# A change to a kernel

A Trainium2 kernel in raw Bass. Each change is traced through the code before it is run; then its result is given, and at the end why.

## The inputs

From the reference program:

~~~python
D_MODEL = 1024
BATCH = 1
SEQ = 512
DEPTH = 1
BRANCH_WIDTH = D_MODEL
N_BRANCH = 3
EPS = 1e-6
NEG_INF = -1e30
FORCED = 1e4
LRU_WIDTH = BRANCH_WIDTH
LRU_BLOCKS = 8
LRU_BLOCK = LRU_WIDTH // LRU_BLOCKS
CONV_WIDTH = 4
LRU_C = 8.0
NSA_HEADS = 16
NSA_KV_HEADS = 4
NSA_GROUP = NSA_HEADS // NSA_KV_HEADS
NSA_HEAD_DIM = BRANCH_WIDTH // NSA_HEADS
NSA_WIDTH = NSA_HEADS * NSA_HEAD_DIM
CMP_BLOCK = 32
CMP_STRIDE = 16
CMP_HIDDEN = 256
SLC_BLOCK = 64
SLC_TOP_N = 8
SLC_Q_BLOCK = 64
WINDOW = 256
Q_BLOCK = 128
GLA_HEADS = 4
GLA_KEY_WIDTH = D_MODEL // 2
GLA_VALUE_WIDTH = BRANCH_WIDTH
GLA_DK = GLA_KEY_WIDTH // GLA_HEADS
GLA_DV = GLA_VALUE_WIDTH // GLA_HEADS
GLA_GATE_RANK = 16
GLA_TAU = 16.0
GLA_CHUNK = 32
REL_BUCKETS = 32
REL_MAX_EXACT = 16
REL_MAX_DIST = 128
D_FF = -(-8 * D_MODEL // (3 * 256)) * 256
IN_WIDTH = sum(IN_SIZES)
DEPTH_2 = 2
N_MIXERS = 2
SSD_D_INNER = 2 * D_MODEL
SSD_HEAD_DIM = 64
SSD_N_HEADS = SSD_D_INNER // SSD_HEAD_DIM
SSD_N_GROUPS = 4
def setup_inputs(seed=0):
    out = dict(first_inputs(seed))
    for name, value in second_inputs(seed + 1).items():
        if name != "x":
            out[name + "_2"] = value
    return out
def setup_inputs(seed=0):
    import zlib
    import numpy as np
    out = dict(_drawn_inputs(seed))
    spreads = {}
    factors = {'lru_b_gates': 8.0,
     'ssd_conv_b_2': 8.0,
     'ssd_d_2': 8.0,
     'ssd_norm_w_2': 8.0,
     'moe_b_router_group_2': 8.0,
     'moe_b_router_expert_2': 7.078}
    for name, (base, spread) in spreads.items():
        noise = np.random.default_rng([zlib.crc32(name.encode()), seed]).standard_normal(out[name].shape)
        drawn = base * np.exp(spread * noise) if base else spread * noise
        out[name] = jnp.asarray(drawn.astype(out[name].dtype))
    for name, factor in factors.items():
        out[name] = (out[name] * factor).astype(out[name].dtype)
    return out
~~~

## The kernel

This version passes the check below. Parts that the changes do not touch are left out, as marked.

~~~python
from contextlib import ExitStack, contextmanager
import numpy as np
import concourse.bass as bass
from concourse import mybir
from concourse.bass import ds
F32 = mybir.dt.float32
F32R = mybir.dt.float32r
I32 = mybir.dt.int32
U32 = mybir.dt.uint32
ALU = mybir.AluOpType
ACT = mybir.ActivationFunctionType
AX = mybir.AxisListType.X
P = 128
S = 512
TT = S // P
D = 1024
KD = D // P
EPS = 1e-6
NEG = -1e30
C_LRU_X, C_LRU_G, C_Q, C_KV = 0, 1024, 2048, 3072
# ... lines 21 to 29 left out
CW = 256
class Settle:
    def __init__(self, eng, sem, base=0):
        self.eng, self.sem, self.base, self.n = eng, sem, base, 0
# ... lines 34 to 49 left out
    K.ident = nc.alloc_sbuf_tensor("ident", [P, P], F32)
    K.vec = nc.alloc_sbuf_tensor("vec", [P, 2, P], F32)
    rows = nc.alloc_sbuf_tensor("vec_rows", [P, 2, P], F32)
# ... lines 53 to 56 left out
    K.col = {}
# ... lines 58 to 71 left out
        def _(pool):
            nc.gpsimd.memset(rows[:, :, :], 0.0).then_inc(zeroed, 1)
            nc.gpsimd.memset(K.ident[:, :], 0.0).then_inc(ident_set, 1)
            pool.wait_ge(ident_set, 1)
            nc.gpsimd.affine_select(out=K.ident[:, :], in_=K.ident[:, :], compare_op=ALU.not_equal, fill=1.0,
                                    base=0, pattern=[[-1, P]], channel_multiplier=1).then_inc(ident_set, 1)
        @block.tensor
        def _(pe):
            pe.wait_ge(ident_set, 2)
            pe.wait_ge(loaded, 16 * n_loads)
            for half in range(2):
                nc.tensor.transpose(K.bank[half][:, 0:P], rows[:, half, :], K.ident[:, :]).then_inc(turned, 1)
        @block.vector
        def _(dve):
            for half in range(2):
                dve.wait_ge(turned, half + 1)
                nc.vector.tensor_copy(K.vec[:, half, :], K.bank[half][:, 0:P]).then_inc(copied, 1)
def vcol(K, name, i=0, n=1):
    half, at = K.col[name]
    return K.vec[:, half, at + i:at + i + n]
def rms_scale(nc, K, src, dst, width=D):
# ... lines 93 to 113 left out
def to_channels(nc, K, src, dst, n, scale=None, residues=False):
# ... lines 115 to 127 left out
        def _(act):
            for k in range(n):
                act.wait_ge(turned, k + 1)
                s = 1.0 if scale is None else scale(k)
                out = (dst.hi if pair else dst)[:, k, 0:S]
                nc.scalar.activation(by_token(out), by_tile(K.bank[k % 8][:, :]), ACT.Copy, scale=s).then_inc(rounded if pair else copied, 1)
        @block.vector
        def _(dve):
            for k in range(n if pair else 0):
                dve.wait_ge(rounded, k + 1)
                s = 1.0 if scale is None else scale(k)
                nc.vector.scalar_tensor_tensor(out=by_token(dst.lo[:, k, 0:S]), in0=by_tile(K.bank[k % 8][:, :]), scalar=s,
                                               in1=by_token(dst.hi[:, k, 0:S].bitcast(F32)), op0=ALU.mult, op1=ALU.subtract).then_inc(copied, 1)
class Pair:
    def __init__(self, mem, nc, name, shape):
        self.hi, self.lo = (mem.enter_context(nc.sbuf_tensor(f"{name}_{part}", shape, F32R)) for part in ("hi", "lo"))
TERMS = (("hi", "hi"), ("hi", "lo"), ("lo", "hi"))
def product(nc, out, a, b, kt, first=0, total=None):
    total = kt if total is None else total
    for k in range(first, first + kt):
        for n, (pa, pb) in enumerate(TERMS):
            last = nc.tensor.matmul(out, a(pa, k), b(pb, k), start=(k == 0 and n == 0), stop=(k == total - 1 and n == len(TERMS) - 1))
    return last
def narrow_product(nc, out, w, x):
    for k in range(KD):
        for n, part in enumerate((x.hi, x.lo)):
            last = nc.tensor.matmul(out, w[:, k, :], part[:, k, :].bitcast(F32), start=(k == 0 and n == 0), stop=(k == KD - 1 and n == 1))
    return last
def part_of(pair, part):
    return pair.hi if part == "hi" else pair.lo
# ... lines 158 to 160 left out
        def _(act):
            for k in range(n):
                nc.scalar.activation(pair.hi[:, k, :], src[:, k, :], ACT.Copy).then_inc(rounded, 1)
        @block.vector
        def _(dve):
            for k in range(n):
                dve.wait_ge(rounded, k + 1)
                nc.vector.tensor_tensor(pair.lo[:, k, :], src[:, k, :], pair.hi[:, k, :].bitcast(F32), ALU.subtract).then_inc(is_split, 1)
# ... lines 169 to 174 left out
        raw = mem.enter_context(nc.sbuf_tensor(f"raw_{nc.next_id()}", [P, 2, kt, CW], F32))
        cut = Pair(mem, nc, f"cut_{nc.next_id()}", [P, 2, kt, CW])
# ... lines 177 to 189 left out
            def _(dve):
                with dve.Fori(0, chunks // 2) as i:
                    for s in range(2):
                        dve.wait_ge(w_loaded[s], i * 16 + 16)
                        dve.wait_ge(products, (i * 2 + s + 1) * tiles)
                        split_weights(nc, dve, raw[:, s], cut.hi[:, s], cut.lo[:, s], w_rounded, i * 2 + s + 1).then_inc(w_split, 1)
# ... lines 196 to 206 left out
            def _(act):
                act.sem_inc(bank_free, 2 * tiles)
                with act.Fori(0, chunks // 2) as i:
                    for b in range(2 * tiles):
                        act.wait_ge(products, (i + 1) * 2 * tiles + b + 1)
                        evacuate(K.bank[b], b % tiles, i * 2 + b // tiles).then_inc(bank_free, 1)
def project_channels(nc, K, w, kt, x, chunks, column, evacuate):
    tiles = CW // P
    def multiply(bank, weights, m):
        return product(nc, bank[:, :], lambda part, k: weights(part)[:, k, m * P:(m + 1) * P], lambda part, k: part_of(x, part)[:, k, :], kt)
    project(nc, K, w, kt, x, chunks, column, tiles, multiply, lambda bank, m, c: evacuate(bank[:, :], c * tiles + m))
def project_tokens(nc, K, w, kt, x, chunks, column, evacuate, rows=lambda t: slice(t * P, (t + 1) * P)):
    def multiply(bank, weights, t):
        return product(nc, bank[:, 0:CW], lambda part, k: part_of(x, part)[:, k, rows(t)], lambda part, k: weights(part)[:, k, :], kt)
    project(nc, K, w, kt, x, chunks, column, TT, multiply, lambda bank, t, c: evacuate(bank[:, 0:CW], t, c))
def project_model(nc, K, w, kt, x, o):
    SLOTS = 3
    with ExitStack() as mem:
        raw = mem.enter_context(nc.sbuf_tensor(f"raw_{nc.next_id()}", [P, SLOTS, D], F32))
        cut = Pair(mem, nc, f"cut_{nc.next_id()}", [P, SLOTS, D])
        with stage(nc, *[f"w_loaded{s}" for s in range(SLOTS)], "w_rounded", "w_split", "products", "done", "kept") as (block, sems):
            w_loaded, (w_rounded, w_split, products, done, kept) = sems[:SLOTS], sems[SLOTS:]
            @block.sync
            def _(sp):
                for k in range(kt):
                    if k >= SLOTS:
                        sp.wait_ge(w_split, k - SLOTS + 1)
                    sp.dma_start(raw[:, k % SLOTS, :], w[k * P:(k + 1) * P, :]).then_inc(w_loaded[k % SLOTS], 16)
# ... lines 235 to 257 left out
            def _(act):
                for b in range(8):
                    act.wait_ge(done, b + 1)
                    nc.scalar.activation(o[:, b // 2, (b % 2) * 512:(b % 2 + 1) * 512], K.bank[b][:, :], ACT.Copy).then_inc(kept, 1)
def lru(nc, K, A, y):
    with ExitStack() as mem:
        sb = lambda n, s: mem.enter_context(nc.sbuf_tensor(n, s, F32))
# ... lines 265 to 272 left out
        wg = sb("lru_wg", [P, 2 * KD, P])
# ... lines 274 to 277 left out
            def _(sp):
                sp.dma_start(wg[:, :, :], A.lru_w_gates[0].rearrange("k n c e -> c (k n) e")).then_inc(wg_loaded, 16)
# ... lines 280 to 347 left out
GW = 640
N_CMP = 31
HD = 64
def rel_bias(nc, K, A):
    K.bias_rows = nc.dram_tensor("bias_rows", (16, GW), F32, kind="Internal").ap()
    oh_dram = nc.inline_tensor(rel_bias_constants(), name="bucket_onehot").ap()
    with ExitStack() as mem:
        sb = lambda n, s: mem.enter_context(nc.sbuf_tensor(n, s, F32))
        oh, table, rows = sb("bucket_oh", [33, GW]), sb("rel_table33", [33, 16]), sb("bias_sb", [16, GW])
        with stage(nc, "loaded", "set", "products", "copied", "stored") as (block, (loaded, is_set, products, copied, stored)):
            @block.vector
            def _(dve):
                nc.vector.memset(table[:, :], 1.0).then_inc(is_set, 1)
# ... lines 361 to 369 left out
            def _(pe):
                pe.wait_ge(loaded, 32)
                for b, (lo, hi) in enumerate(((0, S), (S, GW))):
                    nc.tensor.matmul(K.bank[b][0:16, 0:hi - lo], table[:, :], oh[:, lo:hi], start=True, stop=True).then_inc(products, 1)
            @block.scalar
            def _(act):
                for b, (lo, hi) in enumerate(((0, S), (S, GW))):
                    act.wait_ge(products, b + 1)
                    nc.scalar.activation(rows[:, lo:hi], K.bank[b][0:16, 0:hi - lo], ACT.Copy).then_inc(copied, 1)
# ... lines 379 to 389 left out
            def _(sp):
                for a in range(2):
                    sp.dma_start(pos_rows[:, a * HD:(a + 1) * HD], A.cmp_pos[0, kind]).then_inc(loaded, 16)
                for a in range(2):
                    sp.dma_start(w1[a * HD:(a + 1) * HD, :, :], A.cmp_w1[0, kind].rearrange("(j d) m -> d j m", d=HD)).then_inc(loaded, 16)
                sp.dma_start(w2[:, :, :], A.cmp_w2[0, kind].rearrange("(h p) d -> p h d", p=P)).then_inc(loaded, 16)
# ... lines 396 to 451 left out
        sb = lambda n, s: mem.enter_context(nc.sbuf_tensor(n, s, F32))
# ... lines 453 to 455 left out
        gate = sb("nsa_gate", [P, TT, 48])
# ... lines 457 to 476 left out
        wg = mem.enter_context(nc.sbuf_tensor("gate_w", [P, KD, 48], F32))
        raw = mem.enter_context(nc.sbuf_tensor("q_w", [P, KD, 512], F32))
        cut = Pair(mem, nc, "q_cut", [P, KD, 512])
        gateT = mem.enter_context(nc.sbuf_tensor("gateT", [48, S], F32))
        half = KD // 2
# ... lines 482 to 525 left out
def nsa_attend(nc, K, gp, qT, kT, v, gate, kcT, vc, y):
    UNITS = [(a, i) for a in range(2) for i in range(TT)]
    U = len(UNITS)
    with ExitStack() as mem:
        sb = lambda n, s: mem.enter_context(nc.sbuf_tensor(f"at{gp}_{n}", s, F32))
# ... lines 531 to 541 left out
        with stage(nc, "loaded", "masked", "prepared", "staged", "scored", "biased", "exped", "weighted", "turned", "copied",
# ... lines 543 to 549 left out
            def _(sp):
                src = bass.AP(K.bias_rows.tensor, gp * 8 * GW, [[1, P], [GW, 8], [1, S]])
                sp.dma_start(bias[:, :, :], src).then_inc(loaded, 16)
# ... lines 553 to 568 left out
            def _(pe):
                pe.wait_ge(prepared, 2)
                with pe.Fori(0, 4) as it:
                    pe.wait_ge(staged, it + 1)
                    for step in range(U + 2):
# ... lines 574 to 598 left out
                        if step >= 2:
# ... lines 600 to 602 left out
                            rows = slice(a * HD, (a + 1) * HD)
# ... lines 604 to 701 left out
GH, GC = 4, 32
DV = 256
# ... lines 704 to 708 left out
def gla(nc, K, A, y):
    w = A.w_in[0].rearrange("(k p) m -> p k m", p=P)
    mask_dram = nc.inline_tensor(chunk_mask(), name="gla_chunk_mask").ap()
    with ExitStack() as mem:
        sb = lambda n, s: mem.enter_context(nc.sbuf_tensor(f"gla_{n}", s, F32))
# ... lines 714 to 727 left out
        with stage(nc, "loaded", "zeroed", "attended", "masked", "turned", "copied", "outer", "updated", "inter", "squared",
# ... lines 729 to 731 left out
            def _(sp):
                sp.dma_start(mask[:, :], mask_dram).then_inc(loaded, 16)
            @block.tensor
            def _(pe):
                for t in range(TT):
# ... lines 737 to 754 left out
                    for j in range(PER_TILE):
                        n = t * PER_TILE + j
                        rows = slice(j * GC, (j + 1) * GC)
# ... lines 758 to 770 left out
            def _(dve):
# ... lines 772 to 802 left out
                for t in range(TT):
                    for h in range(GH):
                        cols = slice(h * DV, (h + 1) * DV)
# ... lines 806 to 824 left out
        sb = lambda n, s: mem.enter_context(nc.sbuf_tensor(f"glak_{n}", s, F32))
# ... lines 826 to 833 left out
            def _(sp):
                sp.dma_start(wlr[:, :, :], w[:, :, C_GLA_LR:C_GLA_LR + 16]).then_inc(loaded, 16)
                sp.dma_start(wa2[:, :], A.gla_wa2[0]).then_inc(loaded, 16)
            @block.gpsimd
            def _(pool):
                nc.gpsimd.memset(keep[:, 0, :], 1.0).then_inc(is_set, 1)
                pool.wait_ge(is_set, 1)
                nc.gpsimd.memset(keep[:, 0, 0:S:GC], 0.0).then_inc(is_set, 1)
# ... lines 842 to 885 left out
def gated(nc, K, tiles, load, n_loads, x_gate, x_value, func, combine, n_combine):
    with ExitStack() as mem:
        raw = mem.enter_context(nc.sbuf_tensor(f"raw_{nc.next_id()}", [P, 2, 2, KD, P], F32))
        cut = Pair(mem, nc, f"cut_{nc.next_id()}", [P, 2, 2, KD, P])
        act_out = mem.enter_context(nc.sbuf_tensor(f"gate_{nc.next_id()}", [P, 2, S], F32))
        with stage(nc, "w_loaded0", "w_loaded1", "asked", "w_rounded", "w_split", "products", "acted", "combined", "vec_step") as (
                block, (w0, w1, asked, w_rounded, w_split, products, acted, combined, vec_step)):
            w_loaded = [w0, w1]
# ... lines 894 to 920 left out
            def _(act):
                def round_weights(i, s):
                    act.wait_ge(w_loaded[s], i * (16 * n_loads) + 16 * n_loads)
                    act.wait_ge(products, i * 4 + 2 * s + 2)
                    nc.scalar.activation(cut.hi[:, s], raw[:, s], ACT.Copy).then_inc(w_rounded, 1)
# ... lines 926 to 956 left out
            def _(sp):
                sp.dma_start(g[:, :], broadcast_row(g_row)).then_inc(loaded, 16)
# ... lines 959 to 1011 left out
SH = SG * SE
def layer_norm(nc, K, mix, g_row, b_row):
    with ExitStack() as mem:
        sb = lambda n, s: mem.enter_context(nc.sbuf_tensor(f"ln_{n}_{nc.next_id()}", s, F32))
# ... lines 1016 to 1020 left out
            def _(sp):
                sp.dma_start(g[:, :], broadcast_row(g_row)).then_inc(loaded, 16)
                sp.dma_start(b[:, :], broadcast_row(b_row)).then_inc(loaded, 16)
            @block.scalar
            def _(act):
                act.wait_ge(varied, 1)
                nc.scalar.activation(std[:, :], rstd[:, :], ACT.Sqrt).then_inc(rooted, 1)
# ... lines 1028 to 1057 left out
        sb = lambda n, s: mem.enter_context(nc.sbuf_tensor(f"dt_{n}", s, F32))
# ... lines 1059 to 1063 left out
            def _(sp):
                sp.dma_start(wdt[:, :, :], w[:, :, SI + 3072:SI + 3072 + SH]).then_inc(loaded, 16)
                sp.dma_start(vec[:, 0:1], A.ssd_dt_bias_2.rearrange("a h -> h a")).then_inc(loaded, 16)
                sp.dma_start(vec[:, 1:2], A.ssd_a_log_2.rearrange("a h -> h a")).then_inc(loaded, 16)
# ... lines 1068 to 1104 left out
def ssd_conv(nc, K, xbc, pad):
    n_tiles = xbc.shape[1]
    with nc.sbuf_tensor("conv_acc", [P, 2, S], F32) as acc:
# ... lines 1108 to 1124 left out
            def _(act):
                for n in range(n_tiles):
                    act.wait_ge(convolved, n + 1)
                    nc.scalar.activation(xbc[:, n, pad:pad + S], acc[:, n % 2, :], ACT.Silu).then_inc(acted, 1)
# ... lines 1129 to 1139 left out
        def _(act):
            for k in range(n):
                act.wait_ge(turned, k + 1)
                nc.scalar.activation(dst[:, :, (col + k) * P:(col + k + 1) * P], K.bank[k % 8][:, :].rearrange("p (t c) -> p t c", t=TT),
                                     ACT.Copy).then_inc(copied, 1)
def ssd(nc, K, A, o):
    PAD = 3
    w = A.ssd_w_in_2[0].rearrange("(k p) m -> p k m", p=P)
    with ExitStack() as mem:
        sb = lambda n, s: mem.enter_context(nc.sbuf_tensor(f"ssd_{n}", s, F32))
        z = sb("z", [P, TT, SI])
        with ExitStack() as inner:
            sb2 = lambda n, s: inner.enter_context(nc.sbuf_tensor(f"ssd_{n}", s, F32))
            xbc = sb2("xbc", [P, 24, S + PAD])
            rows = sb2("rows", [P, 4, TT, SH])
# ... lines 1155 to 1171 left out
def ssd_scan(nc, K, A, xbc, xtok, z, rows):
    UNITS = [(t, g) for t in range(TT) for g in range(SG)]
    GWID = SE * SP
    with ExitStack() as mem:
        sb = lambda n, s: mem.enter_context(nc.sbuf_tensor(f"scan_{n}", s, F32))
# ... lines 1177 to 1180 left out
        last_dec = sb("last", [P, 2, SE])
# ... lines 1182 to 1187 left out
        with stage(nc, "loaded", "masked", "spread", "shifted", "exped", "mixed", "scaled", "produced", "moved", "finished",
# ... lines 1189 to 1191 left out
            def _(sp):
                sp.dma_start(dskip[:, :], broadcast_row(A.ssd_d_2[0])).then_inc(loaded, 16)
# ... lines 1194 to 1259 left out
            def _(dve):
# ... lines 1261 to 1263 left out
                for step in range(len(UNITS) + 1):
                    if step < len(UNITS):
# ... lines 1266 to 1274 left out
                        nc.vector.tensor_tensor(dec[:, u % 2], dec[:, u % 2],
                                                rows[:, 0, t, g * SE:(g + 1) * SE].unsqueeze(2).broadcast_to([P, SE, P]), ALU.subtract).then_inc(shifted, 1)
                        dve.wait_ge(exped, u + 1)
                        nc.vector.tensor_tensor(dec[:, u % 2], dec[:, u % 2], cb[:, u % 2, :].unsqueeze(1).broadcast_to([P, SE, P]), ALU.mult).then_inc(mixed, 1)
                    if step >= 1:
                        u = step - 1
                        t, g = UNITS[u]
                        cols = slice(g * GWID, (g + 1) * GWID)
# ... lines 1283 to 1296 left out
                        nc.vector.tensor_tensor(z[:, t, cols], z[:, t, cols], sk, ALU.mult).then_inc(finished, 1)
# ... lines 1298 to 1300 left out
                done(nc.vector.reciprocal(ss[:, 1], ss[:, 0]))
                for t, g in UNITS:
                    cols = slice(g * GWID, (g + 1) * GWID)
                    nc.vector.tensor_scalar(z[:, t, cols], z[:, t, cols], ss[:, 1, t, g:g + 1], None, ALU.mult)
EG, EE, NE = 4, 8, 32
HID = 512
KH = HID // P
NB = -(-((2 * S + NE * (P - 1)) // P) // 2) * 2
FAR_INDEX = 100.0
def moe(nc, K, A, layer, o):
    with ExitStack() as mem:
        sb = lambda n, s, dt=F32: mem.enter_context(nc.sbuf_tensor(f"moe{layer}_{n}", s, dt))
# ... lines 1313 to 1328 stand in the diff
        xT = sb("xT", [P, KD, S])
        to_channels(nc, K, K.x, xT, KD)
        NL = EG + NE
        wr, br = sb("w", [P, KD, NL]), sb("b", [P, NL])
        lg = sb("logit", [P, TT, NL])
        before, ones = sb("before", [P, P]), sb("ones", [P, P])
        iota_e, iota_b, iota_t = sb("iota_e", [P, NE]), sb("iota_b", [P, NB]), sb("iota_t", [P, TT])
        zero = sb("zero", [NB + 2, P])
        g4, e4 = sb("g4", [P, TT, 3, EG]), sb("e4", [P, TT, EG])
        el, cand = sb("el", [P, TT, NE]), sb("cand", [P, TT, NE])
        oh = sb("oh", [P, 3, TT, NE])
# ... lines 1340 to 1346 stand in the diff
        col = lambda i: st[:, i, :]
        wide = lambda i, n: st[:, i, :].unsqueeze(2).broadcast_to([P, TT, n])
        with stage(nc, "loaded", "made", "logits", "vec_step", "asked", "exped", "counted", "zeroed", "x_stored",
                   "reloaded", "turned", "placed") as (
                block, (loaded, made, logits, vec_step, asked, exped, counted, zeroed, x_stored, reloaded, turned, placed)):
            scattered = K.scattered
            @block.sync
            def _(sp):
                sp.dma_start(wr[:, :, 0:EG], A.moe_w_router_group_2[layer].rearrange("(k p) m -> p k m", p=P)).then_inc(loaded, 16)
                sp.dma_start(wr[:, :, EG:NL], A.moe_w_router_expert_2[layer].rearrange("(k p) m -> p k m", p=P)).then_inc(loaded, 16)
                sp.dma_start(br[:, 0:EG], broadcast_row(A.moe_b_router_group_2[layer])).then_inc(loaded, 16)
                sp.dma_start(br[:, EG:NL], broadcast_row(A.moe_b_router_expert_2[layer])).then_inc(loaded, 16)
                sp.dma_start(K.x_rows.rearrange("(t p) d -> p t d", p=P), K.x[:, :, :]).then_inc(x_stored, 16)
                sp.wait_ge(made, 8)
                sp.dma_start(tokens_of.rearrange("(b p) a -> b (p a)", p=P), zero[:, :]).then_inc(zeroed, 16)
# ... lines 1362 to 1365 left out
            def _(pool):
# ... lines 1367 to 1371 left out
                nc.gpsimd.iota(iota_e[:, :], pattern=[[1, NE]], base=0, channel_multiplier=0, allow_small_or_imprecise_dtypes=True).then_inc(made, 1)
                nc.gpsimd.iota(iota_b[:, :], pattern=[[1, NB]], base=0, channel_multiplier=0, allow_small_or_imprecise_dtypes=True).then_inc(made, 1)
                nc.gpsimd.iota(iota_t[:, :], pattern=[[P, TT]], base=0, channel_multiplier=1, allow_small_or_imprecise_dtypes=True).then_inc(made, 1)
                nc.gpsimd.memset(zero[:, :], 0.0).then_inc(made, 1)
# ... lines 1376 to 1378 left out
                pool.wait_ge(zeroed, 16)
# ... lines 1380 to 1384 left out
            def _(pe):
# ... lines 1386 to 1392 left out
                pe.wait_ge(asked, 2)
# ... lines 1394 to 1401 left out
                nc.tensor.transpose(K.bank[2][:, 0:NB + 2], tok_rows[:, :], K.ident[0:NB + 2, 0:NB + 2]).then_inc(turned, 1)
            @block.scalar
            def _(act):
                act.wait_ge(asked, 1)
                nc.scalar.activation(g4[:, :, 1, :], g4[:, :, 0, :], ACT.Exp).then_inc(exped, 1)
                act.wait_ge(asked, 2)
                nc.scalar.activation(col(EX), col(T1), ACT.Exp).then_inc(exped, 1)
            @block.vector
            def _(dve):
# ... lines 1411 to 1424 left out
                nc.vector.tensor_tensor(g4[:, :, 0, :], gl, wide(MX, EG), ALU.subtract).then_inc(asked, 1)
# ... lines 1426 to 1436 left out
                done(nc.vector.tensor_reduce(col(M2), el[:, :, :], AX, ALU.max))
                first_equal(el[:, :, :], M2, iota_e, NE, cand[:, :, :], I2, oh[:, 1])
                done(nc.vector.tensor_tensor(col(T1), col(M2), col(M1), ALU.subtract))
                nc.vector.tensor_tensor(oh[:, 2], oh[:, 0], oh[:, 1], ALU.add).then_inc(asked, 1)
# ... lines 1441 to 1443 left out
                done(nc.vector.tensor_tensor(weight[:, 0, :], col(T2), col(GW1), ALU.mult))
                done(nc.vector.tensor_tensor(weight[:, 1, :], weight[:, 0, :], col(EX), ALU.mult))
                dve.wait_ge(counted, 1)
                done(nc.vector.tensor_copy(cnt[:, :], K.bank[1][:, TT * NE:(TT + 1) * NE]))
                done(nc.vector.tensor_scalar(nblk[:, :], cnt[:, :], 0.0, None, ALU.is_gt))
                for j in range(1, S // P):
                    done(nc.vector.scalar_tensor_tensor(out=nblk[:, :], in0=cnt[:, :], scalar=float(j * P), in1=nblk[:, :], op0=ALU.is_gt, op1=ALU.add))
                done(nc.vector.tensor_tensor_scan(bend[:, :], ones[:, 0:NE], nblk[:, :], 0.0, ALU.mult, ALU.add))
                done(nc.vector.tensor_tensor(tmp32[:, :], bend[:, :], nblk[:, :], ALU.subtract))
                done(nc.vector.tensor_scalar(tmp32[:, :], tmp32[:, :], float(P), None, ALU.mult))
                done(nc.vector.tensor_tensor(rank[:, :, :], K.bank[1][:, 0:TT * NE].rearrange("p (t e) -> p t e", t=TT),
                                             tmp32[:, :].unsqueeze(1).broadcast_to([P, TT, NE]), ALU.add))
                for k in range(2):
                    done(nc.vector.tensor_tensor(cand[:, :, :], rank[:, :, :], oh[:, k], ALU.mult))
                    done(nc.vector.tensor_reduce(destf[:, k, :], cand[:, :, :], AX, ALU.add))
                nc.vector.tensor_copy(dest[:, :, :], destf[:, :, :]).then_inc(placed, 1)
                done(nc.vector.tensor_tensor(cmpb[:, :, :], iota_b[0:1, :].unsqueeze(2).broadcast_to([1, NB, NE]),
# ... lines 1461 to 1587 stand in the diff
            @block.gpsimd
            def _(pool):
                for t in range(TT):
                    for k in range(2):
                        nc.gpsimd.indirect_dma_start(out=picked[:, k, t, :], out_offset=None, in_=K.y_rows,
                                                     in_offset=bass.IndirectOffsetOnAxis(ap=dest[:, k, t:t + 1], axis=0)).then_inc(K.picked[2 * t + k], 16)
            @block.vector
            def _(dve):
                for t in range(TT):
                    dve.wait_ge(K.picked[2 * t], 16)
                    nc.vector.tensor_scalar(o[:, t, :], picked[:, 0, t, :], weight[:, 0, t:t + 1], None, ALU.mult).then_inc(weighed, 1)
                    dve.wait_ge(K.picked[2 * t + 1], 16)
                    dve.wait_ge(weighed, t + 1)
                    nc.vector.scalar_tensor_tensor(out=o[:, t, :], in0=picked[:, 1, t, :], scalar=weight[:, 1, t:t + 1], in1=o[:, t, :],
                                                   op0=ALU.mult, op1=ALU.add).then_inc(summed, 1)
AH = 8
AR = 4
ROPE = 16
def attention_constants():
    half = ROPE // 2
# ... lines 1608 to 1633 left out
            def _(sp):
                sp.dma_start(posi[:, :], broadcast_row(A.positions_2)).then_inc(loaded, 16)
# ... lines 1636 to 1653 left out
            def _(act):
                for k, out in enumerate((sin, cos)):
                    act.wait_ge(reduced, k + 1)
                    nc.scalar.activation(out[:, :], r[:, :], ACT.Sin).then_inc(taken, 1)
def attention(nc, K, A, o):
# ... lines 1659 to 1661 left out
    with ExitStack() as mem:
        sb = lambda n, s: mem.enter_context(nc.sbuf_tensor(f"dil_{n}", s, F32))
        ores = sb("ores", [P, AR, HW])
        with ExitStack() as inner:
            sb2 = lambda n, s: inner.enter_context(nc.sbuf_tensor(f"dil_{n}", s, F32))
            qk = sb2("qk", [P, 3, 8, S])
            v = sb2("v", [P, 3, TT, HW])
            with ExitStack() as early:
                xT = Pair(early, nc, "dil_xT", [P, KD, S])
                to_channels(nc, K, K.x, xT, KD)
                for g in range(3):
# ... lines 1673 to 1676 left out
                    rows = (lambda t: slice(t * P, (t + 1) * P)) if g == 0 else (lambda r: slice(r, S, AR))
# ... lines 1678 to 1683 left out
                def _(sp):
                    sp.dma_start(const[:, :], const_dram).then_inc(loaded, 16)
                    sp.wait_ge(loaded, 16)
# ... lines 1687 to 1691 left out
def attend_residues(nc, K, const, cos, sin, qk, v, ores):
# ... lines 1693 to 1698 left out
    with ExitStack() as mem:
        sb = lambda n, s: mem.enter_context(nc.sbuf_tensor(f"ar_{n}", s, F32))
        src = sb("src", [P, 6, S])
        turned_part = sb("turned", [P, 2, S])
        ready = sb("ready", [P, 6, S])
# ... lines 1704 to 1708 left out
        with stage(nc, "taken", "rotated", "vec_step", "prepared", "scored", "biased", "exped", "turned", "copied", "valued", "kept", "masked",
# ... lines 1710 to 1712 left out
            def _(pe):
                with pe.Fori(0, AH // 2) as it:
# ... lines 1715 to 1720 left out
                    for step in range(U + 2):
                        if step < U:
                            u = step
                            a, r = UNITS[u]
                            rows = slice(a * HD, (a + 1) * HD)
# ... lines 1726 to 1740 left out
                        if step >= 2:
# ... lines 1742 to 1745 left out
                            cols = ds(it * (2 * HD) + a * HD, HD)
# ... lines 1747 to 1773 left out
            def _(dve):
                dve.sem_inc(kept, 1)
                with dve.Fori(0, AH // 2) as it:
                    done = Settle(dve, vec_step, it * PER)
                    for n in range(6):
                        dve.wait_ge(masked, it * 6 + n + 1)
                        part = turned_part[:, n % 2, :]
# ... lines 1781 to 1815 left out
def second_block(nc, K, A):
    with nc.sbuf_tensor("mix", [P, TT, D], F32) as o:
# ... lines 1818 to 1835 left out
def program(nc, A, out, stop=None):
    RESTING.clear()
    K = Names()
    K.stop = stop
    K.bank = [nc.alloc_psum_tensor(f"bank{i}", [P, S], F32) for i in range(8)]
    K.x = nc.alloc_sbuf_tensor("x_tok", [P, TT, D], F32)
# ... lines 1842 to 1844 left out
        def _(sp):
            sp.dma_start(K.x[:, :, :], A.x[0].rearrange("(t p) d -> p t d", p=P)).then_inc(x_loaded, 16)
            sp.wait_ge(x_loaded, 16)
# ... lines 1848 to 1854 left out
            def _(sp):
                sp.dma_start(out[0].rearrange("(t p) d -> p t d", p=P), K.x[:, :, :]).then_inc(x_stored, 16)
                sp.wait_ge(x_stored, 16)
def first_block(nc, K, A):
    with ExitStack() as mem:
        sb = lambda n, s: mem.enter_context(nc.sbuf_tensor(n, s, F32))
        K.hT = Pair(mem, nc, "hT", [P, KD, S])
# ... lines 1862 to 1865 left out
        y = [sb("y0", [P, KD, S])]
# ... lines 1867 to 1869 left out
        y.append(sb("y1", [P, KD, S]))
# ... lines 1871 to 1889 left out
    with ExitStack() as mem:
        K.hT = Pair(mem, nc, "h2T", [P, KD, S])
        with nc.sbuf_tensor("h2_tok", [P, TT, D], F32) as h:
# ... lines 1893 to 1904 left out
    arrays, A = {}, Names()
# ... lines 1906 to 1908 left out
        A.__dict__[name] = nc.dram_tensor(f"in_{name}", a.shape, mybir.dt.from_np(a.dtype), kind="ExternalInput").ap()
# ... lines 1910 to 1913 left out
~~~

## The check

Each version is built for the chip and then run in the instruction-level simulator with its race detector on. The run must end, and the outputs must be finite and agree with the reference within bounds. A version can fail by a data race, a semaphore race, a deadlock, NaN or inf, wrong values, a read of memory that it has not written, or a refusal by the build. The simulator fills memory that was never written with NaN and refuses most reads of bytes that still belong to an earlier tile.

## Change 1, to the kernel above

~~~diff
--- before.py
+++ after.py
@@ -1313,16 +1313,17 @@
         weight = sb("weight", [P, 2, TT])
         dest = sb("dest", [P, 2, TT], U32)
         expert = sb("expert", [1, NB], I32)
+        pairs = sb("pairs", [1, 1], I32)
         idx = sb("idx", [P, NB + 2], U32)
         K.scattered = nc.alloc_semaphore(f"scattered{layer}")
         K.x_gathered = [nc.alloc_semaphore(f"x_gathered{layer}_{s}") for s in range(2)]
         K.picked = [nc.alloc_semaphore(f"picked{layer}_{n}") for n in range(2 * TT)]
-        moe_route(nc, K, A, layer, weight, dest, expert, idx)
-        moe_experts(nc, K, A, layer, expert, idx)
+        moe_route(nc, K, A, layer, weight, dest, expert, pairs, idx)
+        moe_experts(nc, K, A, layer, expert, pairs, idx)
         moe_combine(nc, K, layer, weight, dest, o)
-def moe_route(nc, K, A, layer, weight, dest, expert, idx):
+def moe_route(nc, K, A, layer, weight, dest, expert, pairs, idx):
     K.x_rows = nc.dram_tensor(f"x_rows{layer}", (S, D), F32, kind="Internal").ap()
-    K.y_rows = nc.dram_tensor(f"y_rows{layer}", (NB * P, D), F32, kind="Internal").ap()
+    K.y_rows = nc.dram_tensor(f"y_rows{layer}", ((NB + 2) * P, D), F32, kind="Internal").ap()
     tokens_of = nc.dram_tensor(f"tokens_of_rows{layer}", ((NB + 2) * P, 1), F32, kind="Internal").ap()
     with ExitStack() as mem:
         sb = lambda n, s, dt=F32: mem.enter_context(nc.sbuf_tensor(f"rt{layer}_{n}", s, dt))
@@ -1340,7 +1341,7 @@
         st = sb("st", [P, 12, TT])
         rank = sb("rank", [P, TT, NE])
         cnt, nblk, bend, tmp32 = (sb(n, [P, NE]) for n in ("cnt", "nblk", "bend", "tmp32"))
-        cmpb, fexp = sb("cmpb", [1, NB, NE]), sb("fexp", [1, NB])
+        cmpb, fexp, npairs = sb("cmpb", [1, NB, NE]), sb("fexp", [1, NB]), sb("npairs", [1, 1])
         destf = sb("destf", [P, 2, TT])
         tok_rows = sb("tok_rows", [NB + 2, P])
         MX, EX, SM, GI, GW1, M1, I1, M2, I2, DN, T1, T2 = range(12)
@@ -1461,127 +1462,188 @@
                                              bend[0:1, :].unsqueeze(1).broadcast_to([1, NB, NE]), ALU.is_ge))
                 done(nc.vector.tensor_reduce(fexp[:, :], cmpb[:, :, :], AX, ALU.add))
                 done(nc.vector.tensor_scalar(expert[:, :], fexp[:, :], float(NE - 1), None, ALU.min))
+                done(nc.vector.tensor_scalar(fexp[:, 0:NB // 2], iota_b[0:1, 0:NB:2], bend[0:1, NE - 1:NE], None, ALU.is_lt))
+                done(nc.vector.tensor_reduce(npairs[:, :], fexp[:, 0:NB // 2], AX, ALU.add))
+                done(nc.vector.tensor_copy(pairs[:, :], npairs[:, :]))
                 dve.wait_ge(turned, 1)
                 done(nc.vector.tensor_copy(idx[:, :], K.bank[2][:, 0:NB + 2]))
-def moe_experts(nc, K, A, layer, expert, idx):
-    wg_d = A.moe_w_gate_2[layer].rearrange("e (k p) m -> e p k m", p=P)
-    wu_d = A.moe_w_up_2[layer].rearrange("e (k p) m -> e p k m", p=P)
-    wd_d = A.moe_w_down_2[layer].rearrange("e (k p) m -> e p k m", p=P)
+def moe_experts(nc, K, A, layer, expert, pairs, idx):
+    weights_d = (A.moe_w_gate_2[layer].rearrange("e (k p) m -> e p k m", p=P), A.moe_w_up_2[layer].rearrange("e (k p) m -> e p k m", p=P),
+                 A.moe_w_down_2[layer].rearrange("e (k p) m -> e p k m", p=P))
+    GATE, UP, DOWN = range(3)
+    WN = KD * HID
+    HALF = WN // 2
+    PER_BLOCK = 6
     with ExitStack() as mem:
         sb = lambda n, s, dt=F32: mem.enter_context(nc.sbuf_tensor(f"ex{layer}_{n}", s, dt))
-        wg, wu, wd = sb("wg", [P, 2, KD, HID]), sb("wu", [P, 2, KD, HID]), sb("wd", [P, 2, KH, D])
+        raw = sb("raw", [P, 3, WN])
+        cut = Pair(mem, nc, f"ex{layer}_cut", [P, 2, WN])
         col = sb("col", [P, 2], U32)
         x = sb("x", [P, 2, D])
-        xT = sb("xT", [P, 2, D])
-        gate, h, hT = sb("gate", [P, 2, HID]), sb("h", [P, 2, HID]), sb("hT", [P, 2, HID])
+        xT = Pair(mem, nc, f"ex{layer}_xT", [P, 2, D])
+        gate, h = sb("gate", [P, 2, HID]), sb("h", [P, 2, HID])
+        hT = Pair(mem, nc, f"ex{layer}_hT", [P, 2, HID])
         y = sb("y", [P, 2, D])
+        zero = sb("zero", [P, D])
         TX, GB, UB, HB, DB = K.bank[0:2], K.bank[2], K.bank[3], K.bank[4], K.bank[5:7]
-        with stage(nc, "g_loaded0", "g_loaded1", "u_loaded0", "u_loaded1", "d_loaded0", "d_loaded1",
-                   "named", "asked", "x_turned", "x_kept", "gate_ready", "up_ready", "gate_done", "h_ready", "h_turned", "h_kept", "down_ready", "y_kept",
-                   "y_stored0", "y_stored1") as (
-                block, (g0, g1, u0, u1, d0, d1, named, asked, x_turned, x_kept, gate_ready, up_ready, gate_done, h_ready, h_turned,
-                        h_kept, down_ready, y_kept, y0, y1)):
-            g_loaded, u_loaded, d_loaded, x_loaded, y_stored = (g0, g1), (u0, u1), (d0, d1), K.x_gathered, (y0, y1)
+        slot_of = lambda s, which: (s + which) % 2
+        with stage(nc, "g_loaded", "u_loaded", "d_loaded", "w_rounded", "w_split", "named", "asked", "x_turned", "x_rounded", "x_split",
+                   "gate_ready", "up_ready", "down_ready", "gate_done", "h_ready", "h_turned", "h_rounded", "h_split", "y_kept",
+                   "y_stored0", "y_stored1", "zeroed", "filled") as (
+                block, (g_loaded, u_loaded, d_loaded, w_rounded, w_split, named, asked, x_turned, x_rounded, x_split,
+                        gate_ready, up_ready, down_ready, gate_done, h_ready, h_turned, h_rounded, h_split, y_kept, y_stored0, y_stored1,
+                        zeroed, filled)):
+            w_loaded, x_loaded, y_stored = (g_loaded, u_loaded, d_loaded), K.x_gathered, (y_stored0, y_stored1)
+            def pairs_used(eng):
+                return eng.value_load(pairs[0:1, 0:1], min_val=S * 2 // P // 2, max_val=NB // 2)
             @block.sync
             def _(sp):
-                with sp.Fori(0, NB // 2) as i:
+                n = pairs_used(sp)
+                with sp.Fori(0, n) as i:
                     for s in range(2):
-                        e = sp.value_load(expert[0:1, ds(i * 2 + s, 1)], min_val=0, max_val=NE - 1)
-                        sp.wait_ge(gate_ready, i * 2 + s + 1)
-                        sp.dma_start(wg[:, s], wg_d[ds(e, 1)].rearrange("e p k m -> p (e k) m")).then_inc(g_loaded[s], 16)
-                        sp.wait_ge(up_ready, i * 2 + s + 1)
-                        sp.dma_start(wu[:, s], wu_d[ds(e, 1)].rearrange("e p k m -> p (e k) m")).then_inc(u_loaded[s], 16)
-                        sp.wait_ge(down_ready, i * 2 + s + 1)
-                        sp.dma_start(wd[:, s], wd_d[ds(e, 1)].rearrange("e p k m -> p (e k) m")).then_inc(d_loaded[s], 16)
+                        b = i * 2 + s
+                        e = sp.value_load(expert[0:1, ds(b, 1)], min_val=0, max_val=NE - 1)
+                        for which in range(3):
+                            sp.wait_ge(w_split, b * PER_BLOCK + 2 * which + 2)
+                            sp.dma_start(raw[:, which].rearrange("p (k m) -> p k m", m=HID if which < DOWN else D),
+                                         weights_d[which][ds(e, 1)].rearrange("e p k m -> p (e k) m")).then_inc(w_loaded[which], 16)
+                sp.wait_ge(zeroed, 1)
+                with sp.Fori(n, NB // 2 + 1) as i:
+                    for s in range(2):
+                        sp.dma_start(K.y_rows[ds((i * 2 + s) * P, P), :], zero[:, :]).then_inc(filled, 16)
+                    sp.wait_ge(filled, (i - n) * 32 + 32)
             @block.gpsimd
             def _(pool):
-                def gather(s, b, first):
+                def gather(s, b):
                     nc.gpsimd.tensor_copy(col[:, s:s + 1], idx[:, ds(b, 1)]).then_inc(named, 1)
                     pool.wait_ge(named, b + 1)
                     pool.sem_inc(asked, 1)
                     nc.gpsimd.indirect_dma_start(out=x[:, s, :], out_offset=None, in_=K.x_rows,
                                                  in_offset=bass.IndirectOffsetOnAxis(ap=col[:, s:s + 1], axis=0)).then_inc(x_loaded[s], 16)
-                gather(0, 0, True)
-                with pool.Fori(0, NB // 2) as i:
+                nc.gpsimd.memset(zero[:, :], 0.0).then_inc(zeroed, 1)
+                n = pairs_used(pool)
+                gather(0, 0)
+                with pool.Fori(0, n) as i:
                     for s in range(2):
                         b = i * 2 + s
                         pool.wait_ge(x_turned, b + 1)
-                        gather(1 - s, b + 1, False)
+                        gather(1 - s, b + 1)
+                pool.wait_ge(x_loaded[0], n * 16 + 16)
+                pool.wait_ge(x_loaded[1], n * 16)
             @block.tensor
             def _(pe):
-                def turn_x(s, i_next, b):
-                    pe.wait_ge(x_loaded[s], i_next)
+                def turn_x(s, loads):
+                    pe.wait_ge(x_loaded[s], loads)
                     for k in range(KD):
                         last = nc.tensor.transpose(TX[k // 4][:, (k % 4) * P:(k % 4 + 1) * P], x[:, s, k * P:(k + 1) * P], K.ident[:, :])
                     last.then_inc(x_turned, 1)
-                pe.sem_inc(gate_ready, 2)
-                pe.sem_inc(up_ready, 2)
-                pe.sem_inc(down_ready, 2)
+                def multiply(out, rows, weights, tiles, first, total):
+                    return product(nc, out, lambda part, k: part_of(rows, part)[:, s, k * P:(k + 1) * P], weights, tiles, first, total)
+                pe.sem_inc(up_ready, 1)
+                pe.sem_inc(down_ready, 1)
                 pe.sem_inc(x_turned, 1)
-                turn_x(0, 16, 0)
-                with pe.Fori(0, NB // 2) as i:
+                turn_x(0, 16)
+                with pe.Fori(0, pairs_used(pe)) as i:
                     for s in range(2):
                         b = i * 2 + s
-                        pe.wait_ge(x_kept, b + 1)
-                        pe.wait_ge(g_loaded[s], i * 16 + 16)
+                        pe.wait_ge(x_split, b + 1)
                         pe.wait_ge(gate_done, b + 1)
-                        for k in range(KD):
-                            last = nc.tensor.matmul(GB[:, :], xT[:, s, k * P:(k + 1) * P], wg[:, s, k, :], start=(k == 0), stop=(k == KD - 1))
-                        last.then_inc(gate_ready, 1)
-                        pe.wait_ge(u_loaded[s], i * 16 + 16)
-                        pe.wait_ge(h_ready, b + 1)
-                        for k in range(KD):
-                            last = nc.tensor.matmul(UB[:, :], xT[:, s, k * P:(k + 1) * P], wu[:, s, k, :], start=(k == 0), stop=(k == KD - 1))
-                        last.then_inc(up_ready, 1)
-                        turn_x(1 - s, i * 16 + 16 * (s + 1), b + 1)
+                        for which, bank, ready in ((GATE, GB, gate_ready), (UP, UB, up_ready)):
+                            if which == UP:
+                                pe.wait_ge(h_ready, b + 1)
+                            for half in range(2):
+                                pe.wait_ge(w_split, b * PER_BLOCK + (PER_BLOCK + 2 * which + half + 1))
+                                last = multiply(bank[:, :], xT, lambda part, k: part_of(cut, part)[:, slot_of(s, which), k * HID:(k + 1) * HID],
+                                                KD // 2, half * KD // 2, KD)
+                            last.then_inc(ready, 1)
+                        turn_x(1 - s, i * 16 + 16 * (s + 1))
                         pe.wait_ge(h_ready, b + 2)
                         for k in range(KH):
                             last = nc.tensor.transpose(HB[:, k * P:(k + 1) * P], h[:, s, k * P:(k + 1) * P], K.ident[:, :])
                         last.then_inc(h_turned, 1)
-                        pe.wait_ge(h_kept, b + 1)
-                        pe.wait_ge(d_loaded[s], i * 16 + 16)
+                        pe.wait_ge(h_split, b + 1)
                         pe.wait_ge(y_kept, b + 1)
                         for half in range(2):
-                            for k in range(KH):
-                                last = nc.tensor.matmul(DB[half][:, :], hT[:, s, k * P:(k + 1) * P], wd[:, s, k, half * 512:(half + 1) * 512],
-                                                        start=(k == 0), stop=(k == KH - 1))
+                            pe.wait_ge(w_split, b * PER_BLOCK + (PER_BLOCK + 2 * DOWN + half + 1))
+                            for cols in range(2):
+                                last = multiply(DB[cols][:, :], hT, lambda part, k: part_of(cut, part)[:, slot_of(s, DOWN), k * D + cols * 512:k * D + cols * 512 + 512],
+                                                KH // 2, half * KH // 2, KH)
                         last.then_inc(down_ready, 1)
             @block.scalar
             def _(act):
-                def keep_x(s, b):
+                def round_x(s, b):
                     act.wait_ge(x_turned, b + 2)
-                    nc.scalar.activation(xT[:, s, 0:512], TX[0][:, :], ACT.Copy)
-                    nc.scalar.activation(xT[:, s, 512:D], TX[1][:, :], ACT.Copy).then_inc(x_kept, 1)
+                    nc.scalar.activation(xT.hi[:, s, 0:512], TX[0][:, :], ACT.Copy)
+                    nc.scalar.activation(xT.hi[:, s, 512:D], TX[1][:, :], ACT.Copy).then_inc(x_rounded, 1)
+                def round_weights(s, b, which):
+                    act.wait_ge(w_loaded[which], b * 16 + 16)
+                    for half in range(2):
+                        part = slice(half * HALF, (half + 1) * HALF)
+                        nc.scalar.activation(cut.hi[:, slot_of(s, which), part], raw[:, which, part], ACT.Copy).then_inc(w_rounded, 1)
+                def store(s, i_next, b):
+                    act.wait_ge(y_stored[s], i_next * 16)
+                    nc.scalar.activation(y[:, s, 0:512], DB[0][:, :], ACT.Copy)
+                    nc.scalar.activation(y[:, s, 512:D], DB[1][:, :], ACT.Copy).then_inc(y_kept, 1)
+                    act.wait_ge(y_kept, b + 2)
+                    act.dma_start(K.y_rows[ds(b * P, P), :], y[:, s, :]).then_inc(y_stored[s], 16)
+                def run_block(i, s, first=False):
+                    b = i * 2 + s
+                    act.wait_ge(up_ready, b + 1)
+                    round_weights(s, b, GATE)
+                    act.wait_ge(down_ready, b + 1)
+                    round_weights(s, b, UP)
+                    if not first:
+                        store(1 - s, i + s, b - 1)
+                    act.wait_ge(gate_ready, b + 1)
+                    nc.scalar.activation(gate[:, s, :], GB[:, :], ACT.Silu).then_inc(gate_done, 1)
+                    round_weights(s, b, DOWN)
+                    round_x(1 - s, b + 1)
+                    act.wait_ge(h_turned, b + 1)
+                    nc.scalar.activation(hT.hi[:, s, :], HB[:, :], ACT.Copy).then_inc(h_rounded, 1)
                 act.sem_inc(gate_done, 1)
+                act.sem_inc(y_kept, 1)
                 for s in range(2):
                     act.sem_inc(y_stored[s], 16)
-                keep_x(0, 0)
-                with act.Fori(0, NB // 2) as i:
+                n = pairs_used(act)
+                round_x(0, 0)
+                run_block(0, 0, first=True)
+                run_block(0, 1)
+                with act.Fori(1, n) as i:
+                    run_block(i, 0)
+                    run_block(i, 1)
+                act.wait_ge(down_ready, n * 2 + 1)
+                store(1, n, n * 2 - 1)
+                for s in range(2):
+                    act.wait_ge(y_stored[s], n * 16 + 16)
+            @block.vector
+            def _(dve):
+                def split_x(s, b):
+                    dve.wait_ge(x_rounded, b + 1)
+                    for half in range(2):
+                        part = slice(half * 512, (half + 1) * 512)
+                        last = nc.vector.tensor_tensor(xT.lo[:, s, part], TX[half][:, :], xT.hi[:, s, part].bitcast(F32), ALU.subtract)
+                    last.then_inc(x_split, 1)
+                def split_part(which):
+                    for half in range(2):
+                        part = slice(half * HALF, (half + 1) * HALF)
+                        dve.wait_ge(w_rounded, b * PER_BLOCK + (2 * which + half + 1))
+                        nc.vector.tensor_tensor(cut.lo[:, slot_of(s, which), part], raw[:, which, part],
+                                                cut.hi[:, slot_of(s, which), part].bitcast(F32), ALU.subtract).then_inc(w_split, 1)
+                dve.sem_inc(w_split, PER_BLOCK)
+                dve.sem_inc(h_ready, 1)
+                split_x(0, 0)
+                with dve.Fori(0, pairs_used(dve)) as i:
                     for s in range(2):
                         b = i * 2 + s
-                        act.wait_ge(gate_ready, b + 3)
-                        nc.scalar.activation(gate[:, s, :], GB[:, :], ACT.Silu).then_inc(gate_done, 1)
-                        keep_x(1 - s, b + 1)
-                        act.wait_ge(y_kept, b + 2)
-                        act.dma_start(K.y_rows[ds(b * P, P), :], y[:, s, :]).then_inc(y_stored[s], 16)
-                for s in range(2):
-                    act.wait_ge(y_stored[s], 16 * (NB // 2 + 1))
-            @block.vector
-            def _(dve):
-                dve.sem_inc(h_ready, 1)
-                dve.sem_inc(y_kept, 1)
-                with dve.Fori(0, NB // 2) as i:
-                    for s in range(2):
-                        b = i * 2 + s
+                        split_part(GATE)
+                        split_part(UP)
+                        split_part(DOWN)
                         dve.wait_ge(gate_done, b + 2)
-                        dve.wait_ge(up_ready, b + 3)
+                        dve.wait_ge(up_ready, b + 2)
                         nc.vector.tensor_tensor(h[:, s, :], gate[:, s, :], UB[:, :], ALU.mult).then_inc(h_ready, 1)
-                        dve.wait_ge(h_turned, b + 1)
-                        nc.vector.tensor_copy(hT[:, s, :], HB[:, :]).then_inc(h_kept, 1)
-                        dve.wait_ge(down_ready, b + 3)
-                        dve.wait_ge(y_stored[s], i * 16 + 16)
-                        nc.vector.tensor_copy(y[:, s, 0:512], DB[0][:, :])
-                        nc.vector.tensor_copy(y[:, s, 512:D], DB[1][:, :]).then_inc(y_kept, 1)
+                        split_x(1 - s, b + 1)
+                        dve.wait_ge(h_rounded, b + 1)
+                        nc.vector.tensor_tensor(hT.lo[:, s, :], HB[:, :], hT.hi[:, s, :].bitcast(F32), ALU.subtract).then_inc(h_split, 1)
 def moe_combine(nc, K, layer, weight, dest, o):
     with nc.sbuf_tensor(f"picked{layer}", [P, 2, TT, D], F32) as picked:
         with stage(nc, "weighed", "summed") as (block, (weighed, summed)):
~~~

### Trace

1. The hunks in order.
- `moe`: adds `pairs` [1,1] I32 and passes it to `moe_route` and `moe_experts`.
- `K.y_rows` grows to `(NB + 2) * P` rows.
- `moe_route`: adds `npairs`, plus three DVE instructions on `fexp`, `iota_b`, `bend`.
- `moe_experts` buffers: `raw` has 3 slots, `cut` is a pair with 2 slots, `xT` and `hT` become pairs, `zero` is new. Banks TX 0-1, GB 2, UB 3, HB 4, DB 5-6 are unchanged.
- SP: weight loads run for `n` trips, then a zero fill of unused rows, with `filled`.
- Pool: memset of `zero`, gathers for `n` trips, two final waits.
- PE: three-term products by halves.
- ACT: rounding, stores, a peeled first pair. DVE: splits and the gate product.

2. Pair count. (1024+4064)//128 = 39, rounded up to even: NB = 40. `bend[NE-1]` is the total block count T, from 8 to 39. The `is_lt` over `iota_b[0:1, 0:NB:2]` marks 0, 2, .., 38 below T, and the sum is ceil(T/2), 4 to 20. `min_val` is 1024//128//2 = 4 and `max_val` is 20. `fexp` is overwritten only after `expert` has read it, with `done` between. `iota_b` and `bend` were already read for `cmpb`. The fp32 to I32 copy is exact. All T blocks fall below 2n, so no used block is skipped.

3. Space per partition: raw 48 KiB, cut 64, x 8, xT 16, gate and h 8, hT 8, y 8, zero 4, together 164 KiB. With `K.x` 16, `mix` 16, ident 0.5, vec and rows 2, the sum is 198.5 KiB plus under 1 KiB of small tables. The Trainium skill's SBUF page gives about 208 KiB usable. About 9 KiB remain, though left-out allocations cannot be added.

4. Can `raw` be overwritten early? SP waits `w_split >= b*6 + 2*which + 2`. DVE starts it at 6. At b=0 the waits are 2, 4, 6, all met. At b=1 GATE needs 8, reached after both halves of block 0's GATE; DVE waited for `w_rounded` first, so ACT's read is also done. At b=2 DOWN needs 18, which is block 1's DOWN. Each `w_loaded` has one DMA in flight, and ACT awaits all of `b*16+16`, so the DMA page's warning about shared semaphores is not triggered.

5. `cut` slots. The jobs run G0→0, U0→1, D0→0, G1→1, U1→0, D1→1, G2→0. Each overwrites the job two earlier.
- GATE b replaces UP b-1: ACT waits `up_ready >= b+1`, and the start value 1 plus b blocks gives b+1.
- UP b replaces DOWN b-1: `down_ready >= b+1`, likewise.
- DOWN b replaces GATE b: `gate_ready >= b+1`, which starts at 0 and has b+1 after block b.
- DVE's `lo` follows `w_rounded`, inheriting the order. PE waits `w_split >= 6b+6+2*which+half+1`, the exact half count.

6. Layout and accumulation. GATE and UP are 8 tiles of 512, so a half of 2048 holds k 0..3; `product` gets kt=4 and first 0 or 4. DOWN is 4 tiles of 1024, a half holding k 0..1, with kt=2 and first 0 or 2. `start` comes only at k=0, n=0, and `stop` at the last term. DB[0] and DB[1] interleave their groups, but they are different banks, so by the skill's PSUM page one `first_mm` does not clear the other. Both operands are F32R. The closure names `s`, `which` and `cols` are used immediately within their trip.

7. Path of x. Gathers 0 and 1 fill slots 0 and 1. Pool at b waits `x_turned >= b+1`, so block b-1 was transposed before slot 1-s and `col` are reused. At b=1 this is 2, meaning block 0 turned. PE's load waits are 16(i+1) for slot 1 and 16(i+2) for slot 0, matching the counts. The last gather is block 2n, at most 40 in `idx` of 42. Pool's last waits, 16n+16 and 16n, are the exact totals.
TX: does PE rewrite it under DVE? PE waits `x_split >= b+1` before turning block b+1, and `split_x` waited for `x_rounded`; ACT, DVE and PE never overlap there. `xT.hi` of slot 1-s is rewritten after `gate_ready >= b+1`, behind all of block b-1's matmuls, and `lo` follows `x_rounded`.

8. Other banks. GB is rewritten after `gate_done >= b+1`, which starts at 1. UB is rewritten after `h_ready >= b+1`. ACT reads HB, then DVE reads it after `h_rounded`; PE's next transpose is behind its own `h_split` wait. DB is rewritten after `y_kept >= b+1`. DVE reads one PSUM and one SBUF input in each subtraction that reads a bank, which is legal.

9. Stores. `store(1-s, i+s, b-1)` at i=0, s=1 stores block 0 after `y_stored[0] >= 16`, the start value. At i=3, s=0 it stores block 5 in slot 1 and waits 48: 16 plus blocks 1 and 3 makes 48. The last, `store(1, n, n*2-1)`, waits 16n, then both final waits 16n+16 equal 16 plus n stores. The DMA waits `y_kept >= stored block + 2`, a true completion count. `down_ready >= b+1` precedes each store and `n*2+1` the last.

10. Is there a cycle? At block b ACT waits for DOWN of b-1. PE needs DOWN weights of b-1, rounded in ACT's previous block; `h_split` of b-1, whose `h_rounded` was also in that block; and `y_kept >= b`, raised by the store of b-2, again in that block. Then PE GATE b needs the rounded GATE, available. DVE waits on DOWN b before the gate product; ACT rounds DOWN right after Silu, needing `gate_ready` and the loaded DOWN weights. PE UP b needs `h_ready >= b+1`, already there. PE `turn_x` follows, freeing `round_x`, then `h_ready`, `h_turned`, `h_rounded`, `h_split`. At b=0 the starts w_split=6, up=1, down=1, x_turned=1, h_ready=1, y_kept=1, gate_done=1 open the waits on earlier blocks. No cycle.

11. Reuse of gate, h and hT. Slot s returns two blocks later. ACT has then waited for DOWN of b-1, which follows h of b-1 and all of b-2, so `gate` and `hT.hi` are free. DVE writes `h` after waiting `h_rounded` of b-1, behind PE's read of `h` of b-2, and `hT.lo` after `h_rounded` of b.

12. Zero fill. For n=20, i=20 writes blocks 40 and 41, inside 42. For n=4 it writes blocks 8 to 41. Stores end at 2n-1, so nothing overlaps. `zeroed` orders Pool's memset before SP's read. Each trip issues two DMAs and waits the total `(i-n)*32+32`, so none is left in flight. The combine stage gathers only rows of used blocks, all stored.

13. `pairs` is written by DVE in the route stage and read by all engines in the next. The body of `stage` is left out; `expert` crosses the same boundary to SP. Whether every engine takes `value_load` and a register loop start is not printed, and the Trainium skill does not say. The three-term split keeps the dropped term to lo times lo, so accuracy should hold.

14. Weighing: no fault was found. The riskiest new access is ACT's write of `cut.hi` into a rotating slot; `act.wait_ge(up_ready, b + 1)` and its two companions close it. The residual risk is unseen space or dynamic-loop limits. The forecast is a pass.

Verdict before the run: it passes the check (chance of passing: 77 in 100).

### Result

The version was refused by the build.

~~~text
negative_wait: it waits on a semaphore against a negative constant, or a register that may be negative, for which a chip waits for ever: leave such a wait out: ['SP_tmp_11809', 'SP_tmp_16349']
loaded_wait: it waits on a semaphore against a value that is loaded from memory and that nothing bounds; a chip waits for ever on a negative one: load it with value_load(min_val=, max_val=), which asserts them, or wait against max(value, 0): ['SP_tmp_11809', 'SP_tmp_16349']
~~~

## Trying a fix

Both lines of the message name the same two SP registers, used as wait values that may be negative and have no bound. In the printed SP code of `moe_experts`, one wait subtracts: `sp.wait_ge(filled, (i - n) * 32 + 32)`, added by the change. Two registers likely mean its two builds, one per layer. `n` is loaded with bounds 4 and 20, and `i` runs from `n` to 20, so the true values start at 32. Bounds taken separately allow 4 - 20, or -480 after scaling, since they lose that `i` starts at `n`. One repair is a target without a difference. Each of the `n` weight trips can add 32 to `filled`, which makes the exact target `i * 32 + 32`. Other printed register targets, such as `n * 16` and `n * 2 + 1`, subtract nothing.

~~~diff
--- before.py
+++ after.py
@@ -1508,9 +1508,10 @@
                             sp.dma_start(raw[:, which].rearrange("p (k m) -> p k m", m=HID if which < DOWN else D),
                                          weights_d[which][ds(e, 1)].rearrange("e p k m -> p (e k) m")).then_inc(w_loaded[which], 16)
+                    sp.sem_inc(filled, 32)
                 sp.wait_ge(zeroed, 1)
                 with sp.Fori(n, NB // 2 + 1) as i:
                     for s in range(2):
                         sp.dma_start(K.y_rows[ds((i * 2 + s) * P, P), :], zero[:, :]).then_inc(filled, 16)
-                    sp.wait_ge(filled, (i - n) * 32 + 32)
+                    sp.wait_ge(filled, i * 32 + 32)
             @block.gpsimd
             def _(pool):
~~~

The weight loop leaves `filled` at 32n; the first fill trip adds two DMAs and waits for 32n + 32, and every later target is again the full total, at most 672. The same engine does the increments and the DMAs in order, as ACT does for `y_stored`. The risk is that the build cannot bound `i` itself when its loop starts at the register `n`, or that the refusal hid a later fault. A pass is more likely than not. Chance of passing: 70 in 100.

The patched version passed the check.

The run confirms that the patched wait passes this check; it was not run on a chip. The patch removes the refusal without changing what the program waits for: each fill trip still awaits the same completions, and no overlap or part of the change is given up. The executed value of the old wait was never below 32, so the patch repairs no wait that would have hung; it writes the same wait in a form that the build accepts. That the two registers are one per layer stays a guess at left-out lines. "Other printed register targets" do not all "subtract nothing": `store(1, n, n*2-1)` subtracts the constant 1, though never one register from another.

## Why change 1 failed

The rule is the message's: a semaphore wait value has to be provably non-negative, and one that derives from a memory load needs a bound that the build can see. Bounding `n` alone did not satisfy the build for a difference from it. The messages do not print the range that the build worked out, so the figure -480 is inferred from the two ranges taken separately. Before the change the loops of `moe_experts` ran a constant `NB // 2` trips from 0, so no loaded register entered a wait value there.

On a chip. The build refuses this version, so no program exists and nothing reaches a chip.

The trace in hindsight. Step 12 went wrong in what it asked. It visited the wait on `filled` and checked only that the count was exact once the loop runs, as if a value correct at run time were also acceptable to the build. Step 2 already had 4 and 20 as the limits of `n`; combining them independently would have shown the possible negative operand.

Step 13 asked about `value_load` and a register loop start, which the patched version keeps and the build accepts, but not about subtracting one such register from another. Step 14 then named the `cut.hi` slots as the riskiest access, while the new subtraction was the more unusual construct.

On recount the thresholds of steps 4 and 5 and the totals of steps 7 and 9 hold.

To carry over. When a change makes a semaphore wait value from registers, such as a loop index minus a loaded register, compute its lowest value from their ranges taken independently. If that can be negative, expect this build to refuse the wait, even where the loop bounds keep the executed value positive.
